# A change to a kernel

A Trainium2 kernel in Tile. Each change is traced through the code before it is run; then its result is given, and at the end why.

## The inputs

From the reference program:

~~~python
D_MODEL = 1024
BATCH = 1
SEQ = 512
DEPTH = 1
HEAD_DIM = 64
N_META = 16
BLOCK_Q = 128
SB_HEADS = 4
SP_HEADS = 4
IDX_HEADS = 8
IDX_DIM = 32
TOPK_MAX = 256
DF_HEADS = 4
N_BUCKETS = 32
MAX_DISTANCE = 128
N_BIAS_HEADS = SP_HEADS + DF_HEADS
D_FF = 2816
CONV_WIDTH = 3
EPS = 1e-6
NEG_INF = -1e30
SB_W = SB_HEADS * HEAD_DIM
SP_W = SP_HEADS * HEAD_DIM
DF_W = DF_HEADS * 2 * HEAD_DIM
SPLITS = (SB_W, SB_W, SB_W,
          SP_W, SP_W, SP_W,
          IDX_HEADS * IDX_DIM, IDX_DIM, IDX_HEADS,
          DF_W, DF_W, DF_W,
          D_MODEL, D_MODEL, D_MODEL)
D_IN = sum(SPLITS)
kernel_name = 'hybrid_gated_sb_dsa_diff_convglu'
_first_inputs = setup_inputs
_narrow_inputs = setup_inputs
~~~

The reference program's inputs, by name, type and shape:

~~~text
x: float32 [1, 512, 1024]
meta_tokens: float32 [16, 1024]
rel_bias: float32 [32, 8]
attn_norm: float32 [1, 1024]
w_in: float32 [1, 1024, 6440]
b_gate: float32 [1, 3072]
q_norm_sp: float32 [1, 64]
k_norm_sp: float32 [1, 64]
q_norm_df: float32 [1, 64]
k_norm_df: float32 [1, 64]
lam_q1: float32 [1, 64]
lam_k1: float32 [1, 64]
lam_q2: float32 [1, 64]
lam_k2: float32 [1, 64]
subln_df: float32 [1, 128]
w_br_sb: float32 [1, 256, 1024]
w_br_sp: float32 [1, 256, 1024]
w_br_df: float32 [1, 512, 1024]
w_out: float32 [1, 1024, 1024]
ffn_norm: float32 [1, 1024]
w_up: float32 [1, 1024, 5632]
conv_w: float32 [1, 3, 2816]
conv_b: float32 [1, 2816]
w_down: float32 [1, 2816, 1024]
~~~

## The kernel

This version passes the check below. Parts that the changes do not touch are left out, as marked.

~~~python
import math
from contextlib import ExitStack
import concourse.bass as bass
from concourse import mybir
from concourse.masks import make_identity
from concourse._compat import with_exitstack
F32 = mybir.dt.float32
F32R = mybir.dt.float32r
AF = mybir.ActivationFunctionType
OP = mybir.AluOpType
PSUM = bass.MemoryType.PSUM
DRAM = bass.MemoryType.DRAM
P = 128
D = 1024
T = 528
NM = 16
Q0 = 14
TQ = T - Q0
HQ = TQ - 256
TH = T // 2
DFF = 2816
NF = DFF // P
KT = D // P
TOPK = 132
ROUNDS = (TOPK + 7) // 8
# ... lines 26 to 32 stand in the diff
NPAR = C_LAM + 4 * 64
W_IX, W_QIX, W_UNIT, W_GATE = 0, 1, 3, 27
W_BR, W_OUT, W_UP, W_DN = 51, 59, 67, 111
NCHUNK = 133
DBG = {}
def nk(i):
    return NM + P * (i + 1)
@with_exitstack
def tile_kernel(ctx: ExitStack, tc, hT, wpk, par, relb, onehot, yT):
    nc = tc.nc
    V, S, G, PE = nc.vector, nc.scalar, nc.gpsimd, nc.tensor
    def dump(name, ap):
        if name in DBG:
            nc.sync.dma_start(DBG[name], ap)
    const = ctx.enter_context(tc.tile_pool(name="const", bufs=1))
    wp = ctx.enter_context(tc.tile_pool(name="wp", bufs=2))
    dram = ctx.enter_context(tc.tile_pool(name="dram", bufs=1, space=DRAM))
    ps = ctx.enter_context(tc.tile_pool(name="ps", bufs=1, space=PSUM))
    xstack = ExitStack()
    with tc.using_default_side("right"):
        xp = xstack.enter_context(tc.tile_pool(name="xp", bufs=1))
    att = ExitStack()
    ap_ = att.enter_context(tc.tile_pool(name="att", bufs=1))
    def psd():
        return ps.tile([P, 512], F32, tag="d", bufs=3, name="psd")
# ... lines 58 to 68 stand in the diff
    def pc(c):
        return prm[:, c:c + 1]
    ident = const.tile([P, P], F32, name="ident")
    make_identity(nc, ident)
    onesd = const.tile([P, P], F32, name="onesd")
    V.memset(onesd, -0.5 / D)
    ones2 = const.tile([P, P], F32, name="ones2")
    V.memset(ones2, -0.5 / 128)
    blk = const.tile([P, P], F32, name="blk")
    V.memset(blk, 0.0)
    V.memset(blk[0:64, 0:64], -0.5 / 64)
    V.memset(blk[64:128, 64:128], -0.5 / 64)
    eps = const.tile([P, 1], F32, name="eps")
    V.memset(eps, EPS)
    one = const.tile([P, 1], F32, name="one")
    V.memset(one, 1.0)
    cmask = const.tile([P, T], F32, name="cmask")
    G.memset(cmask, 0.0)
    G.affine_select(cmask, cmask, pattern=[[-1, T]], compare_op=OP.is_ge, fill=NEG, base=400,
                    channel_multiplier=1)
    smask = const.tile([P, P], F32, name="smask")
    G.memset(smask, 0.0)
    G.affine_select(smask, smask, pattern=[[-1, P]], compare_op=OP.is_gt, fill=NEG, base=0,
                    channel_multiplier=1)
    smeta = const.tile([2, NM], F32, name="smeta")
    G.memset(smeta, 0.0)
    G.affine_select(smeta, smeta, pattern=[[-1, NM]], compare_op=OP.is_gt, fill=NEG, base=Q0,
                    channel_multiplier=1)
    gq = const.tile([P, 2], F32, name="gq")
    V.tensor_scalar(gq[:, 0:1], pc(C_QSP), 0.125, None, OP.mult)
    V.tensor_scalar(gq[:, 1:2], pc(C_QDF), 0.125, None, OP.mult)
    gsub = const.tile([P, 1], F32, name="gsub")
    V.tensor_scalar(gsub, pc(C_SUB), 1.0 - LAM_INIT, None, OP.mult)
    lam = const.tile([P, 4], F32, name="lam")
    lt = const.tile([P, 2, 64], F32, name="lt")
    V.tensor_tensor(lt[:, 0], prm[:, C_LAM:C_LAM + 64], prm[:, C_LAM + 64:C_LAM + 128], OP.mult)
    V.tensor_tensor(lt[:, 1], prm[:, C_LAM + 128:C_LAM + 192], prm[:, C_LAM + 192:C_LAM + 256], OP.mult)
    V.reduce_sum(lam[:, 0:2], lt, axis=mybir.AxisListType.X)
    S.activation(lam[:, 2:4], lam[:, 0:2], AF.Exp)
    nlam = const.tile([P, 1], F32, name="nlam")
# ... lines 109 to 118 stand in the diff
            r = wp.tile([P, 8, P], F32, tag="raw", bufs=3, name=f"wr{k}")
            nc.sync.dma_start(r, wpk[k].rearrange("p (j c) -> p j c", c=P))
            wraw[k] = r
    def prep(k):
        if k is None or k in wsp:
            return
        load(k)
        r = wraw[k]
        wh = wp.tile([P, 8, P], F32R, tag="wh", bufs=2, name=f"wh{k}")
        wl = wp.tile([P, 8, P], F32R, tag="wl", bufs=2, name=f"wl{k}")
        S.copy(wh, r)
        V.tensor_tensor(wl, r, wh, OP.subtract)
        wsp[k] = (wh, wl)
# ... lines 132 to 188 stand in the diff
    def dense(k, evac, halves=HALQ, q0=Q0):
        prep(k)
        prep(after.get(k))
        for hf, (o, n) in enumerate(halves):
            d = psd()
            s0 = q0 + o
# ... lines 195 to 204 stand in the diff
        hh = tmp(F32R)
        S.copy(hh[:96, :n], raw[:96, :n])
# ... lines 207 to 220 stand in the diff
        ql = tmp(F32R)
        def ev_qix(hf, o, n, d):
            raw = tmp()
            V.tensor_tensor(raw[:, :n], d, rs[:, Q0 + o:Q0 + o + n], OP.mult)
            S.copy(qh[:, o:o + n], raw[:, :n])
            V.tensor_tensor(ql[:, o:o + n], raw[:, :n], qh[:, o:o + n], OP.subtract)
        dense(W_QIX + g, ev_qix)
# ... lines 228 to 254 stand in the diff
                V.max(m8, work[i])
# ... lines 256 to 272 stand in the diff
            if scale is None:
                V.tensor_tensor(raw[:, o:o + n], d, rs[:, r0:r0 + n], OP.mult)
            else:
# ... lines 276 to 359 stand in the diff
            S.activation(a[:m, o:o + w], st[:m, :w], AF.Abs)
            sts.append(st)
        S.activation(a[:m, :n], a[:m, :n], AF.Exp, scale=-1.0)
# ... lines 363 to 505 stand in the diff
        def ev(hf, o, n, d):
            V.tensor_tensor(g[:, m % 4, o:o + n], d, rs[:, Q0 + o:Q0 + o + n], OP.mult)
        dense(W_GATE + 8 * br + m, ev)
        G.tensor_scalar(g[:, m % 4], g[:, m % 4], pc(C_BG + 8 * br + m), None, OP.add)
# ... lines 510 to 525 stand in the diff
                mm3(d[:, :n], [(k, (m % per) * nkt + j, j) for j in range(nkt)],
                    lambda j: ys[j][0][:, o:o + n], lambda j: ys[j][1][:, o:o + n])
                V.tensor_tensor(g[:, o:o + n], g[:, o:o + n], d[:, :n], OP.mult)
# ... lines 529 to 567 stand in the diff
    uh = ffn.tile([P, KT, TQ], F32R, name="uh")
    ul = ffn.tile([P, KT, TQ], F32R, name="ul")
    rs2 = ffn.tile([P, TQ], F32, name="rs2")
# ... lines 571 to 577 stand in the diff
        prep(k)
        prep(after.get(k))
        for o, n in HALQ:
            d = psd()
            mm3(d[:, :n], [(k, j, j) for j in range(KT)], lambda kt: mh[:, kt, o:o + n],
                lambda kt: ml[:, kt, o:o + n])
            V.tensor_tensor(hm[:, m, o:o + n], hm[:, m, o:o + n], d[:, :n], OP.add)
        g = pc(C_FN + m)
        S.activation(uh[:, m], hm[:, m], AF.Copy, scale=g)
        V.scalar_tensor_tensor(ul[:, m], hm[:, m], g, uh[:, m], OP.mult, OP.subtract)
        sq = ss if m == 0 else ft()
        S.activation(sq, hm[:, m], AF.Square)
# ... lines 590 to 599 stand in the diff
    al = fa.tile([P, NF, 512], F32R, name="al")
# ... lines 601 to 611 stand in the diff
            V.tensor_tensor(g[:, o:o + n], d, rs2[:, o:o + n], OP.mult)
        up(W_UP + 2 * f, ev_g, HALQ)
        c = ft()
        S.activation(c[:, :512], g[:, 0:512], AF.Identity, bias=pc(C_CB + f), scale=pc(C_CW + f))
        for e in (1, 2):
            V.scalar_tensor_tensor(c[:, :512], g[:, e:e + 512], pc(C_CW + NF * e + f), c[:, :512], OP.mult, OP.add)
        S.activation(c[:, :512], c[:, :512], AF.Silu)
        a = ft()
        def ev_v(o, n, d):
            V.tensor_tensor(a[:, o - 2:o - 2 + n], d, rs2[:, o:o + n], OP.mult)
        up(W_UP + 2 * f + 1, ev_v, ((2, 256), (258, 256)))
        G.tensor_tensor(a[:, :512], a[:, :512], c[:, :512], OP.mult)
        S.copy(ah[:, f], a[:, :512])
        G.tensor_tensor(al[:, f], a[:, :512], ah[:, f], OP.subtract)
    for m in range(8):
        y = ft()
        d0, d1 = psd(), psd()
        e0, e1 = m * NF, (m + 1) * NF
        chunks = sorted({e // 8 for e in range(e0, e1)})
        for c in chunks:
            k = W_DN + c
            prep(k)
            prep(after.get(k))
            es = [e for e in range(e0, e1) if e // 8 == c]
            for hf, d in enumerate((d0, d1)):
                mm3(d[:, :256], [(k, e % 8, e - e0) for e in es],
                    lambda kt: ah[:, kt, 256 * hf:256 * hf + 256],
                    lambda kt: al[:, kt, 256 * hf:256 * hf + 256],
                    start=es[0] == e0, stop=es[-1] == e1 - 1)
        for hf, d in enumerate((d0, d1)):
# ... lines 642 to 644 left out
def layout(x, meta_tokens, rel_bias, attn_norm, w_in, b_gate, q_norm_sp, k_norm_sp, q_norm_df,
# ... lines 646 to 656 left out
    kix, wix = w[:, 1792:1824], w[:, 1824:1832]
    ix = np.concatenate([kix, kix, kix, wix, np.zeros((D, 24), f)], 1)
    chunks = [tiles(ix), tiles(w[:, 1536:1792])]
    for o, n in ((0, 256), (768, 256), (1832, 512)):
        for u in range(n // P):
            for c in range(3):
                chunks.append(tiles(w[:, o + c * n + u * P:o + c * n + (u + 1) * P]))
    chunks.append(tiles(w[:, 3368:]))
    for b in (w_br_sb, w_br_sp, w_br_df):
        t = tiles(A(b)[0])
        per = 8 // t.shape[2]
        chunks.append(t.reshape(8 // per, per, P, t.shape[2], P).transpose(0, 2, 1, 3, 4))
    chunks.append(tiles(A(w_out)[0]))
    t = tiles(A(w_up)[0])
    chunks.append(np.stack([t[:NF], t[NF:]], 1).reshape(2 * NF, P, KT, P))
    t = tiles(A(w_down)[0])
    chunks.append(t.transpose(0, 2, 1, 3).reshape(NF, 8, P, P).transpose(0, 2, 1, 3))
    wpk = np.concatenate([c.reshape(-1, P, 1024) for c in chunks], 0)
    assert wpk.shape[0] == NCHUNK
    cols = lambda a: A(a).reshape(-1, P).T
    two = lambda a: np.concatenate([A(a)[0], A(a)[0]])[:, None]
    lam = np.concatenate([A(a)[0] for a in (lam_q1, lam_k1, lam_q2, lam_k2)])
    par = np.concatenate([
        cols(attn_norm), cols(ffn_norm), cols(b_gate), two(q_norm_sp), two(k_norm_sp), two(q_norm_df),
        two(k_norm_df), cols(subln_df), cols(conv_b), cols(conv_w), np.broadcast_to(lam, (P, 256))], 1)
    assert par.shape[1] == NPAR
    rel = 527 - np.arange(NREL)
    n = np.maximum(rel, 0)
    large = 16 + (np.log(np.maximum(n, 1).astype(f) / f(16)) / f(math.log(8)) * f(16)).astype(np.int32)
    bucket = np.where(n < 16, n, np.minimum(large, 31))
    bucket = np.where(rel < 0, 32, bucket)
# ... lines 688 to 693 stand in the diff
    import numpy as _np
    import concourse.bacc as _bacc
    import concourse.tile as _tile
    from concourse.bass_utils import run_bass_kernel_spmd as _run
    arrays = layout(**inputs)
    nc = _bacc.Bacc("TRN2", target_bir_lowering=False, num_devices=1)
    args = [nc.dram_tensor(n, a.shape, mybir.dt.from_np(a.dtype), kind="ExternalInput").ap()
            for n, a in arrays.items()]
    out = nc.dram_tensor("yT", (D, 512), F32, kind="ExternalOutput").ap()
    with _tile.TileContext(nc) as tc:
        tile_kernel(tc, *args, out)
    r = _run(nc, [arrays], core_ids=[0])
    return _np.ascontiguousarray(r.results[0]["yT"].T)[None]
~~~

## The check

Each version is built for the chip and then run in the instruction-level simulator with its race detector on. The run must end, and the outputs must be finite and agree with the reference within bounds. A version can fail by a data race, a semaphore race, a deadlock, NaN or inf, wrong values, a read of memory that it has not written, or a refusal by the build. The simulator fills memory that was never written with NaN and refuses most reads of bytes that still belong to an earlier tile. Tile gives a tile its slot at its first write; tiles of one tag take their slots in the order in which the code first writes them, while other ready work may be reordered; a deadlock over slots is found when the kernel is built. The race detector takes semaphore waits and drains, with what follows from them, as order. Queue order serves between TensorE's matmuls and transposes, except in the row-tile case below; on another engine it does not order a compute instruction's write after an earlier compute instruction's read, whatever the distance. It also counts as data races, when nothing orders them, two engines on one PSUM bank and 32-partition quadrant, reads included; two matmuls from different row tiles of one tiling mode into one bank and quadrant; and two Pool instructions in which different Q7 cores both read or both write the same 16 partitions, the cores being counted from each operand's start partition. A wait on an engine's compute instruction covers its earlier compute instructions. Most reads of SBUF or PSUM bytes last written under another tensor's name are refused, padding included.

## Change 1, to the kernel above

~~~diff
--- before.py
+++ after.py
@@ -26,7 +26,7 @@
 NEG = -1e30
 EPS = 1e-6
 LAM_INIT = 0.8 - 0.6 * math.exp(-0.3 * 0)
-NREL = 655
+NREL = 656
 NB = 4
 C_AN, C_FN, C_BG, C_QSP, C_KSP, C_QDF, C_KDF, C_SUB, C_CB, C_CW, C_LAM = (
     0, 8, 16, 40, 41, 42, 43, 44, 45, 67, 133)
@@ -58,11 +58,45 @@
     def pss():
         return ps.tile([P, 512], F32, tag="s", bufs=2, name="pss")
     def pst():
-        return ps.tile([P, 512], F32, tag="t", bufs=1, name="pst")
+        return ps.tile([P, 512], F32, tag="t", bufs=2, name="pst")
     def psy():
-        return ps.tile([P, 512], F32, tag="y", bufs=2, name="psy")
+        return ps.tile([P, 512], F32, tag="y", bufs=1, name="psy")
+    caps = {"tmp": 13, "qk": 8, "v": 4, "y": 8, "W": 3, "pt": 6, "ptm": 4}
+    free = dict(caps)
+    def give(tag, n=1):
+        free[tag] += n
+        assert free[tag] <= caps[tag], tag
+    def take(tag, n=1):
+        free[tag] -= n
+        assert free[tag] >= 0, tag
+    def wait(tag, n=1):
+        while free[tag] < n:
+            yield 1
+        take(tag, n)
     def tmp(dt=F32):
-        return ap_.tile([P, T], dt, tag="tmp", bufs=12, name="tmp")
+        return ap_.tile([P, T], dt, tag="tmp", bufs=caps["tmp"], name="tmp")
+    def mm(*a, **k):
+        tc.keep_in_program_order(PE.matmul(*a, **k))
+    def transpose(out, x):
+        tc.keep_in_program_order(PE.transpose(out, x, ident[:x.shape[0], :x.shape[0]]))
+    streams = []
+    now = [0]
+    def spawn(gen, delay=1):
+        streams.append([gen, now[0] + delay])
+    def tick():
+        now[0] += 1
+        for s in list(streams):
+            if s[1] <= now[0]:
+                try:
+                    s[1] = now[0] + (next(s[0]) or 1)
+                except StopIteration:
+                    streams.remove(s)
+    def until(cond):
+        n = 0
+        while not cond():
+            tick()
+            n += 1
+            assert n < 10000, (free, now)
     S.preload_act_table_set("natural_log_exp_and_others")
     prm = const.tile([P, NPAR], F32, name="prm")
     nc.sync.dma_start(prm, par)
@@ -109,10 +143,12 @@
     V.tensor_tensor(nlam, lam[:, 3:4], lam[:, 2:3], OP.subtract)
     V.tensor_scalar(nlam, nlam, -LAM_INIT, None, OP.add)
     wraw, wsp = {}, {}
-    order = (list(range(W_UNIT + 6)) + list(range(W_GATE, W_GATE + 8))
-             + list(range(W_UNIT + 6, W_UNIT + 12)) + list(range(W_GATE + 8, W_GATE + 16))
-             + list(range(W_BR, W_BR + 4)) + list(range(W_UNIT + 12, W_GATE))
-             + list(range(W_GATE + 16, W_BR)) + list(range(W_BR + 4, NCHUNK)))
+    U = lambda u: [W_UNIT + 3 * u + e for e in range(3)]
+    GT = lambda br, m: [W_GATE + 8 * br + m + e for e in range(4)]
+    order = ([W_IX, W_QIX, W_QIX + 1] + U(0) + U(1) + GT(0, 0) + U(2) + U(3) + GT(0, 4) + U(4)
+             + [W_BR, W_BR + 1] + GT(1, 0) + U(5) + GT(1, 4) + U(6) + [W_BR + 2, W_BR + 3] + U(7)
+             + GT(2, 0) + GT(2, 4) + list(range(W_BR + 4, NCHUNK)))
+    assert sorted(order) == list(range(NCHUNK))
     after = dict(zip(order, order[1:]))
     def load(k):
         if k is not None and k not in wraw:
@@ -132,57 +168,71 @@
         load(after.get(after.get(k)))
     def mm3(out, prs, xh, xl, start=True, stop=True):
         n = len(prs)
+        c = 0
         for pas in range(3):
             for e, (k, j, kt) in enumerate(prs):
                 wh, wl = wsp[k]
                 w = wl if pas == 2 else wh
                 x = xl if pas == 1 else xh
-                PE.matmul(out, w[:, j, :], x(kt), start=start and pas == 0 and e == 0,
-                          stop=stop and pas == 2 and e == n - 1)
+                mm(out, w[:, j, :], x(kt), start=start and pas == 0 and e == 0,
+                   stop=stop and pas == 2 and e == n - 1)
+                c += 1
+                if c % 8 == 0:
+                    tick()
     HALF = ((0, TH), (TH, TH))
     HALQ = ((0, HQ), (HQ, 256))
     xh = xp.tile([P, KT, T], F32R, name="xh")
     xl = xp.tile([P, KT, T], F32R, name="xl")
     rs = const.tile([P, T], F32, name="rs")
     st0, st1 = pss(), pss()
-    load(0)
+    load(W_IX)
     for kt in range(KT):
         h = tmp()
         nc.sync.dma_start(h, hT[:, kt])
         sq = tmp()
         S.activation(sq, h, AF.Square)
         for (o, n), st in zip(HALF, (st0, st1)):
-            PE.matmul(st[:, :n], onesd, sq[:, o:o + n], start=kt == 0, stop=kt == KT - 1)
+            mm(st[:, :n], onesd, sq[:, o:o + n], start=kt == 0, stop=kt == KT - 1)
         S.activation(xh[:, kt], h, AF.Copy, scale=pc(C_AN + kt))
         V.scalar_tensor_tensor(xl[:, kt], h, pc(C_AN + kt), xh[:, kt], OP.mult, OP.subtract)
-        if kt == 0:
-            prep(0)
-            load(1)
-    def rstd(dst, st, n):
-        y0 = tmp()
-        a = tmp()
+        if kt == 1:
+            prep(W_IX)
+            load(W_QIX)
+    def rstd(dst, st, y0, a):
         S.activation(dst, st, AF.Ln, bias=eps, scale=-2.0)
-        S.activation(y0[:, :n], dst, AF.Exp, scale=-0.5)
-        G.tensor_tensor(a[:, :n], y0[:, :n], y0[:, :n], OP.mult)
-        V.scalar_tensor_tensor(a[:, :n], st, -0.5 * EPS, a[:, :n], OP.add, OP.mult)
-        V.scalar_tensor_tensor(dst, a[:, :n], 1.5, y0[:, :n], OP.add, OP.mult)
+        S.activation(y0, dst, AF.Exp, scale=-0.5)
+        G.tensor_tensor(a, y0, y0, OP.mult)
+        V.scalar_tensor_tensor(a, st, -0.5 * EPS, a, OP.add, OP.mult)
+        V.scalar_tensor_tensor(dst, a, 1.5, y0, OP.add, OP.mult)
+    y0, a0 = tmp(), tmp()
     for (o, n), st in zip(HALF, (st0, st1)):
-        rstd(rs[:, o:o + n], st[:, :n], n)
-    dump("rs", rs)
-    rb = ap_.tile([33, 8 * P], F32, tag="G", bufs=4, name="rb")
-    oh = ap_.tile([33, NREL], F32, tag="v", bufs=4, name="oh")
-    G.dma_start(rb, relb)
-    G.dma_start(oh, onehot)
+        rstd(rs[:, o:o + n], st[:, :n], y0[:, o:o + n], a0[:, o:o + n])
     gd = dram.tile([8, P, NREL], F32, name="gd")
-    for h in range(8):
-        for o, n in ((0, 328), (328, 327)):
-            st = pss()
-            PE.matmul(st[:, :n], rb[:, h * P:(h + 1) * P], oh[:, o:o + n], start=True, stop=True)
-            t = tmp()
-            S.copy(t[:, :n], st[:, :n])
-            G.dma_start(gd[h, :, o:o + n], t[:, :n])
+    def bias_stream():
+        rb = ap_.tile([97, 8 * P], F32, tag="G", bufs=4, name="rb")
+        rbs = ap_.tile([97, 8 * P], F32R, tag="G", bufs=4, name="rbs")
+        yield from wait("v", 2)
+        oh = ap_.tile([97, NREL], F32, tag="v", bufs=4, name="oh")
+        ohr = ap_.tile([97, NREL], F32R, tag="v", bufs=4, name="ohr")
+        G.dma_start(rb, relb)
+        G.dma_start(oh, onehot)
+        S.copy(ohr, oh)
+        S.copy(rbs, rb)
+        V.tensor_tensor(rbs[64:97], rb[64:97], rbs[64:97], OP.subtract)
+        yield 10
+        for h in range(8):
+            for o in (0, NREL // 2):
+                st = pst()
+                mm(st[:, :NREL // 2], rbs[:, h * P:(h + 1) * P], ohr[:, o:o + NREL // 2], start=True, stop=True)
+                yield from wait("tmp")
+                t = tmp()
+                S.copy(t[:, :NREL // 2], st[:, :NREL // 2])
+                G.dma_start(gd[h, :, o:o + NREL // 2], t[:, :NREL // 2])
+                give("tmp")
+                yield 2
+        give("v", 2)
     def bias_tile(h):
-        w = ap_.tile([P, T], F32, tag="W", bufs=3, name=f"W{h}")
+        w = ap_.tile([P, T], F32, tag="W", bufs=caps["W"], name=f"W{h}")
         g = gd[h]
         G.dma_start(w, bass.AP(g.tensor, g.offset + P - 1, [[NREL - 1, P], [1, T]]))
         return w
@@ -195,10 +245,13 @@
             mm3(d[:, :n], [(k, j, j) for j in range(KT)], lambda kt: xh[:, kt, s0:s0 + n],
                 lambda kt: xl[:, kt, s0:s0 + n])
             evac(hf, o, n, d[:, :n])
-    dense_t = lambda k, evac: dense(k, evac, HALF, 0)
-    kst = ap_.tile([96, T], F32R, tag="y", bufs=10, name="kst")
-    wix = tmp()
+    def dense_t(k, evac):
+        dense(k, evac, HALF, 0)
+    take("y")
+    kst = ap_.tile([96, T], F32R, tag="y", bufs=caps["y"], name="kst")
+    wix = ap_.tile([P, T], F32, tag="tmp", bufs=caps["tmp"], name="wix")
     wcol = ap_.tile([P, NB, 8], F32, tag="wcol", bufs=1, name="wcol")
+    take("tmp", 5)
     def ev_ix(hf, o, n, d):
         raw = tmp()
         V.tensor_tensor(raw[:, :n], d, rs[:, o:o + n], OP.mult)
@@ -207,14 +260,18 @@
         S.copy(kst[0:64, o:o + n], hh[0:64, :n])
         V.tensor_tensor(kst[64:96, o:o + n], raw[64:96, :n], hh[64:96, :n], OP.subtract)
         S.copy(wix[96:104, o:o + n], raw[96:104, :n])
-    dense_t(W_IX, ev_ix)
-    for i in range(NB):
+    def wcol_stream():
+        yield 4
         t = pst()
-        c0 = NM + P * i
-        PE.matmul(t[:, :8], wix[96:104, c0:c0 + P], ident[96:104, 96:104], start=True, stop=True)
-        V.tensor_copy(wcol[:, i], t[:, :8])
+        for i in range(NB):
+            c0 = NM + P * i
+            mm(t[:, 8 * i:8 * i + 8], wix[96:104, c0:c0 + P], ident[96:104, 96:104], start=True, stop=True)
+        V.tensor_copy(wcol, t[:, :8 * NB].rearrange("p (i j) -> p i j", j=8))
     def gtile(rows, dt, name):
         return ap_.tile([rows, 4, TQ], dt, tag="G", bufs=4, name=name)
+    spawn(bias_stream())
+    dense_t(W_IX, ev_ix)
+    spawn(wcol_stream())
     qst = [gtile(96, F32R, f"qst{g}") for g in range(2)]
     for g in range(2):
         qh = tmp(F32R)
@@ -228,27 +285,31 @@
         for j in range(4):
             for r, src in ((0, qh), (32, ql), (64, qh)):
                 G.dma_start(qst[g][r:r + 32, j, :], src[32 * j:32 * j + 32, :TQ])
+    give("tmp", 5)
     work = [ap_.tile([P, nk(i) + 4], F32, tag=f"work{i}", bufs=1, name=f"work{i}") for i in range(NB)]
     negs = [w[:, :nk(i)] for i, w in enumerate(work)]
+    picked = []
     def pieces(i):
         n = nk(i)
         return ((0, n),) if n <= 512 else ((0, n // 2), (n // 2, n // 2))
-    def topk_task():
+    def topk_stream():
+        yield 6
         for i in range(NB):
             c0 = 2 + P * i
             V.memset(work[i][:, nk(i):], -2e38)
             for j in range(8):
                 for o, n in pieces(i):
                     st = pss()
-                    PE.matmul(st[:, :n], qst[j // 4][:, j % 4, c0:c0 + P], kst[:, o:o + n],
-                              start=True, stop=True)
+                    mm(st[:, :n], qst[j // 4][:, j % 4, c0:c0 + P], kst[:, o:o + n], start=True, stop=True)
+                    yield from wait("tmp")
                     r = tmp()
                     S.activation(r[:, :n], st[:, :n], AF.Relu)
                     acc = cmask[:, 384 - P * i + o:384 - P * i + o + n] if j == 0 else work[i][:, o:o + n]
                     V.scalar_tensor_tensor(work[i][:, o:o + n], r[:, :n], wcol[:, i, j:j + 1], acc,
                                            OP.mult, OP.add)
-                if j % 4 == 3:
-                    yield
+                    give("tmp")
+                    yield 1
+        give("y")
         for r in range(ROUNDS):
             for i in range(NB):
                 m8 = ap_.tile([P, 8], F32, tag="m8", bufs=8, name="m8")
@@ -256,17 +317,63 @@
                 if r == ROUNDS - 1:
                     V.memset(m8[:, TOPK - 8 * r:], -2e38)
                 V.match_replace(work[i], m8, work[i], -3e38)
-            yield
+                yield 1
+            yield 2
         for i in range(NB):
             V.tensor_scalar(negs[i], negs[i], -3e38, NEG, OP.not_equal, OP.mult)
-        yield
-    def split(raw, n, name):
-        h = ap_.tile([P, T], F32R, tag="qk", bufs=8, name=name + "h")
-        l = ap_.tile([P, T], F32R, tag="qk", bufs=8, name=name + "l")
+        picked.append(1)
+    def headnorm(raw, n, gain, mat):
+        yield from wait("tmp", 4)
+        sq, r, y0, a = tmp(), tmp(), tmp(), tmp()
+        G.tensor_tensor(sq[:, :n], raw[:, :n], raw[:, :n], OP.mult)
+        yield 4
+        for o, w in (HALQ if n == TQ else HALF):
+            st = pst()
+            mm(st[:, :w], mat, sq[:, o:o + w], start=True, stop=True)
+            rstd(r[:, o:o + w], st[:, :w], y0[:, o:o + w], a[:, o:o + w])
+            yield 2
+        V.scalar_tensor_tensor(raw[:, :n], raw[:, :n], gain, r[:, :n], OP.mult, OP.mult)
+        give("tmp", 4)
+    def qk_stream(unit, e, raw, n, gain):
+        if gain is not None:
+            yield from headnorm(raw, n, gain, blk)
+        yield from wait("qk", 2)
+        h = ap_.tile([P, T], F32R, tag="qk", bufs=caps["qk"], name="qkh")
+        l = ap_.tile([P, T], F32R, tag="qk", bufs=caps["qk"], name="qkl")
         S.copy(h[:, :n], raw[:, :n])
         G.tensor_tensor(l[:, :n], raw[:, :n], h[:, :n], OP.subtract)
-        return h, l
-    def proj_raw(k, toks, scale=None):
+        give("tmp")
+        unit[e] = (h, l)
+    def v_stream(unit, raw, paired):
+        yield from wait("v", 2)
+        w = 192 if paired else P
+        vh = ap_.tile([P, 5, w], F32R, tag="v", bufs=caps["v"], name="vh")
+        vl = ap_.tile([P, 5, w], F32R, tag="v", bufs=caps["v"], name="vl")
+        def view(t, r, b0, b1):
+            if paired:
+                x = t[0:r, b0:b1]
+                return bass.AP(t.tensor, x.offset, x.ap[:2] + ((128, 2), (1, 64)))
+            return t[0:r, b0:b1]
+        def pview(t, r, nb):
+            x = t[0:r, :nb * P]
+            return x.rearrange("p (b h c) -> p b h c", h=2, c=64) if paired else x.rearrange("p (b c) -> p b c", c=P)
+        if paired:
+            G.memset(vh[:, :, 64:128].bitcast(F32), 0.0)
+            G.memset(vl[:, :, 64:128].bitcast(F32), 0.0)
+        yield 2
+        for r, b0, b1 in ((P, 1, 5), (NM, 0, 1)):
+            t = pst()
+            for b in range(b0, b1):
+                c0 = 0 if b == 0 else NM + P * (b - 1)
+                transpose(t[:r, (b - b0) * P:(b - b0 + 1) * P], raw[:, c0:c0 + r])
+            S.copy(view(vh, r, b0, b1), pview(t, r, b1 - b0))
+            V.tensor_tensor(view(vl, r, b0, b1), pview(t, r, b1 - b0), view(vh, r, b0, b1), OP.subtract)
+            yield 2
+        give("tmp")
+        unit["v"] = (vh, vl)
+    def proj(k, toks, scale=None):
+        until(lambda: free["tmp"] >= 1)
+        take("tmp")
         raw = tmp()
         def ev(hf, o, n, d):
             r0 = Q0 + o if toks == TQ else o
@@ -276,84 +383,78 @@
                 V.scalar_tensor_tensor(raw[:, o:o + n], d, scale, rs[:, r0:r0 + n], OP.mult, OP.mult)
         (dense if toks == TQ else dense_t)(k, ev)
         return raw
-    def headnorm(raw, n, gain, mat):
-        sq = tmp()
-        G.tensor_tensor(sq[:, :n], raw[:, :n], raw[:, :n], OP.mult)
-        r = tmp()
-        for o, w in (HALQ if n == TQ else HALF):
-            st = pss()
-            PE.matmul(st[:, :w], mat, sq[:, o:o + w], start=True, stop=True)
-            rstd(r[:, o:o + w], st[:, :w], w)
-        V.scalar_tensor_tensor(raw[:, :n], raw[:, :n], gain, r[:, :n], OP.mult, OP.mult)
-    def vsplit(raw, paired):
-        w = 192 if paired else P
-        vh = ap_.tile([P, 5, w], F32R, tag="v", bufs=4, name="vh")
-        vl = ap_.tile([P, 5, w], F32R, tag="v", bufs=4, name="vl")
-        def view(t, r, b0, b1):
-            if paired:
-                return bass.AP(t.tensor, t[0:r, b0:b1].offset, t[0:r, b0:b1].ap[:2] + ((128, 2), (1, 64)))
-            return t[0:r, b0:b1]
-        def pview(t, r, nb):
-            x = t[0:r, :nb * P]
-            return x.rearrange("p (b h c) -> p b h c", h=2, c=64) if paired else x.rearrange("p (b c) -> p b c", c=P)
-        if paired:
-            G.memset(vh[:, :, 64:128].bitcast(F32), 0.0)
-            G.memset(vl[:, :, 64:128].bitcast(F32), 0.0)
-        for r, b0, b1 in ((P, 1, 5), (NM, 0, 1)):
-            t = pst()
-            for b in range(b0, b1):
-                c0 = 0 if b == 0 else NM + P * (b - 1)
-                PE.transpose(t[:r, (b - b0) * P:(b - b0 + 1) * P], raw[:, c0:c0 + r], ident)
-            S.copy(view(vh, r, b0, b1), pview(t, r, b1 - b0))
-            V.tensor_tensor(view(vl, r, b0, b1), pview(t, r, b1 - b0), view(vh, r, b0, b1), OP.subtract)
-        return vh, vl
-    def scores(out, r0, qk, c0, m, o, n, stop=True):
-        qh, ql, kh, kl = qk
+    def scores(out, r0, unit, c0, m, o, n):
+        (qh, ql), (kh, kl) = unit["q"], unit["k"]
         rr = slice(r0, r0 + 64)
         for e, (a, b) in enumerate(((qh, kh), (ql, kh), (qh, kl))):
-            PE.matmul(out, a[rr, c0:c0 + m], b[rr, o:o + n], start=e == 0, stop=e == 2)
-    def softmax_scores(r0, qk, i, bias):
-        m, c0, n = (2, 0, NM) if i < 0 else (P, 2 + P * i, nk(i))
-        s = tmp()
+            mm(out, a[rr, c0:c0 + m], b[rr, o:o + n], start=e == 0, stop=e == 2)
+    def span(i):
+        return (2, 0, NM, ((0, NM),)) if i < 0 else (P, 2 + P * i, nk(i), pieces(i))
+    def wtile(i):
+        if i < 0:
+            return ap_.tile([2, NM], F32, tag="pm", bufs=8, name="pm")
+        return tmp()
+    def taketmp(i, n):
+        if i >= 0:
+            yield from wait("tmp", n)
+    def softmax_scores(s, sm, r0, unit, i, bias):
+        m, c0, n, pcs = span(i)
         mx = ap_.tile([P, 2], F32, tag="mx", bufs=6, name="mx")
-        sm = ap_.tile([P, 1], F32, tag="sm", bufs=8, name="sm")
-        pcs = ((0, NM),) if i < 0 else pieces(i)
         for e, (o, w) in enumerate(pcs):
             st = pss()
-            scores(st[:m, :w], r0, qk, c0, m, o, w)
-            V.tensor_tensor_reduce(s[:m, o:o + w], st[:m, :w], bias(i)[:m, o:o + w], -1.0,
+            scores(st[:m, :w], r0, unit, c0, m, o, w)
+            V.tensor_tensor_reduce(s[:m, o:o + w], st[:m, :w], bias[:m, o:o + w], -1.0,
                                    3e38 if e == 0 else mx[:m, e - 1:e], OP.add, OP.min, mx[:m, e:e + 1])
-        S.activation(s[:m, :n], s[:m, :n], AF.Exp, bias=mx[:m, len(pcs) - 1:len(pcs)], scale=-1.0,
-                     accum_out=sm[:m])
-        return s, sm, m, n
-    def weights_sp(r0, qk, i, bias):
-        s, sm, m, n = softmax_scores(r0, qk, i, bias)
-        r = ap_.tile([P, 1], F32, tag="sm", bufs=8, name="r")
-        V.reciprocal(r[:m], sm[:m])
-        V.tensor_scalar(s[:m, :n], s[:m, :n], r[:m], None, OP.mult)
+        S.activation(s[:m, :n], s[:m, :n], AF.Exp, bias=mx[:m, len(pcs) - 1:len(pcs)], scale=-1.0, accum_out=sm)
+    def weights_sp(unit, e, i):
+        m, c0, n, pcs = span(i)
+        wt = unit["W"][e]
+        yield from taketmp(i, 2)
+        s = wtile(i)
+        if i < 0:
+            b = wt[:, 400 - Q0:400 - Q0 + NM]
+        else:
+            b = tmp()
+            G.tensor_tensor(b[:, :n], wt[:, 384 - P * i:384 - P * i + n], negs[i], OP.add)
+            yield 2
+        r = ap_.tile([P, 2], F32, tag="r2", bufs=6, name="r2")
+        softmax_scores(s, r[:m, 0:1], 64 * e, unit, i, b)
+        V.reciprocal(r[:m, 1:2], r[:m, 0:1])
+        V.tensor_scalar(s[:m, :n], s[:m, :n], r[:m, 1:2], None, OP.mult)
+        if i >= 0:
+            give("tmp")
+        yield 1 if i < 0 else 2
         return s
-    def weights_df(qk, i, bias):
-        s1, sm1, m, n = softmax_scores(0, qk, i, bias)
-        s2, sm2, m, n = softmax_scores(64, qk, i, bias)
-        r = ap_.tile([P, 2], F32, tag="r2", bufs=4, name="r2")
-        V.reciprocal(r[:m, 0:1], sm1[:m])
-        V.reciprocal(r[:m, 1:2], sm2[:m])
-        V.tensor_tensor(r[:m, 1:2], r[:m, 1:2], nlam[:m], OP.mult)
-        G.tensor_scalar(s2[:m, :n], s2[:m, :n], r[:m, 1:2], None, OP.mult)
-        V.scalar_tensor_tensor(s1[:m, :n], s1[:m, :n], r[:m, 0:1], s2[:m, :n], OP.mult, OP.add)
+    def weights_df(unit, e, i):
+        m, c0, n, pcs = span(i)
+        wt = unit["W"][0]
+        b = wt[:, 400 - Q0:400 - Q0 + NM] if i < 0 else wt[:, 384 - P * i:384 - P * i + n]
+        yield from taketmp(i, 2)
+        s1, s2 = wtile(i), wtile(i)
+        r = ap_.tile([P, 4], F32, tag="r4", bufs=6, name="r4")
+        softmax_scores(s1, r[:m, 0:1], 0, unit, i, b)
+        yield 1 if i < 0 else 2
+        softmax_scores(s2, r[:m, 1:2], 64, unit, i, b)
+        V.reciprocal(r[:m, 2:4], r[:m, 0:2])
+        V.tensor_tensor(r[:m, 3:4], r[:m, 3:4], nlam[:m], OP.mult)
+        G.tensor_scalar(s2[:m, :n], s2[:m, :n], r[:m, 3:4], None, OP.mult)
+        V.scalar_tensor_tensor(s1[:m, :n], s1[:m, :n], r[:m, 2:3], s2[:m, :n], OP.mult, OP.add)
+        if i >= 0:
+            give("tmp")
+        yield 1 if i < 0 else 2
         return s1
     def rev(ap):
         pat = [tuple(x) for x in ap.ap]
         st, n = pat[-1]
         return bass.AP(ap.tensor, ap.offset + (n - 1) * st, pat[:-1] + [(-st, n)])
-    def weights_sb(r0, qk, i):
-        m, c0, n = (2, 0, NM) if i < 0 else (P, 2 + P * i, nk(i))
-        pcs = ((0, NM),) if i < 0 else pieces(i)
+    def weights_sb(unit, e, i):
+        m, c0, n, pcs = span(i)
+        yield from taketmp(i, 2)
+        a, c = wtile(i), wtile(i)
         sts = []
-        a = tmp()
         for o, w in pcs:
             st = pss()
-            scores(st[:m, :w], r0, qk, c0, m, o, w)
+            scores(st[:m, :w], 64 * e, unit, c0, m, o, w)
             if o + w == n:
                 dg = st[:m, w - NM:w] if i < 0 else st[:, w - P:w]
                 V.tensor_tensor(dg, dg, smeta if i < 0 else smask, OP.add)
@@ -363,143 +464,146 @@
         S.activation(a[:m, :n], a[:m, :n], AF.Ln, bias=one[:m])
         for (o, w), st in zip(pcs, sts):
             V.scalar_tensor_tensor(a[:m, o:o + w], st[:m, :w], 0.0, a[:m, o:o + w], OP.max, OP.add)
-        c = tmp()
         V.tensor_tensor_scan(rev(c[:m, :n]), one[:m].to_broadcast([m, n]), rev(a[:m, :n]), 0.0, OP.mult, OP.add)
         for (o, w), st in zip(pcs, sts):
             V.tensor_tensor(c[:m, o:o + w], st[:m, :w], c[:m, o:o + w], OP.subtract)
         S.activation(c[:m, :n], c[:m, :n], AF.Exp)
+        if i >= 0:
+            give("tmp")
+        yield 1 if i < 0 else 4
         return c
-    def pt_tile(rows, w, name):
-        if rows == NM:
-            return ap_.tile([NM, HQ], F32R, tag="ptm", bufs=4, name=name)
-        return ap_.tile([P, 512], F32R, tag="pt", bufs=6, name=name)
-    def transposed(ws, hf):
-        out = {}
-        def evac(t, rows, w):
-            th, tl = pt_tile(rows, w, "pth"), pt_tile(rows, w, "ptl")
-            S.copy(th[:, :w], t[:rows, :w])
-            V.tensor_tensor(tl[:, :w], t[:rows, :w], th[:, :w], OP.subtract)
-            return th, tl
-        def group(parts):
+    BLOCKS = ((-1, 0, 1), (2, 3))
+    GROUPS = (([(0, (0, 1)), (1, (1,))],),
+              ([(0, (2, 3)), (1, (2, 3))], [(2, (2, 3)), (3, (3,))]))
+    jobs = []
+    def weight_stream(unit, fn, heads):
+        while not ("q" in unit and "k" in unit):
+            yield 1
+        yield 4
+        for hf in range(2):
+            for e in range(heads):
+                ws = {}
+                for i in BLOCKS[hf]:
+                    ws[i] = yield from fn(unit, e, i)
+                jobs.append((unit, hf, e, heads, ws, now[0] + 4))
+        give("qk", 4)
+        for w in unit.get("W", ()):
+            give("W")
+        unit["weighted"] = True
+    def value_stream():
+        while True:
+            while not jobs:
+                yield 1
+            unit, hf, e, heads, ws, t0 = jobs.pop(0)
+            while now[0] < t0 or "v" not in unit:
+                yield 1
+            vh, vl = unit["v"]
+            tr = []
+            def evac(t, rows, w):
+                if rows == NM:
+                    th, tl = (ap_.tile([NM, HQ], F32R, tag="ptm", bufs=caps["ptm"], name="ptm") for _ in range(2))
+                else:
+                    th, tl = (ap_.tile([P, 512], F32R, tag="pt", bufs=caps["pt"], name="pt") for _ in range(2))
+                S.copy(th[:, :w], t[:rows, :w])
+                V.tensor_tensor(tl[:, :w], t[:rows, :w], th[:, :w], OP.subtract)
+                return th, tl
+            yield from wait("ptm", 2)
             t = pst()
             o = 0
-            where = []
-            for b, qs in parts:
-                where.append((b, o, qs))
-                for i in qs:
-                    PE.transpose(t[:, o:o + P], ws[i][:, NM + P * b:NM + P * (b + 1)], ident)
-                    o += P
-            th, tl = evac(t, P, o)
-            for b, o, qs in where:
-                w = P * len(qs)
-                out[b] = (th[:, o:o + w], tl[:, o:o + w], HALQ[hf][1] - w, w)
-        t = pst()
-        o = 0
-        for i in ((-1, 0, 1), (2, 3))[hf]:
-            m = 2 if i < 0 else P
-            PE.transpose(t[:NM, o:o + m], ws[i][:m, :NM], ident[:m, :m])
-            o += m
-        th, tl = evac(t, NM, o)
-        out[-1] = (th[:, :o], tl[:, :o], 0, o)
-        if hf == 0:
-            group([(0, (0, 1)), (1, (1,))])
-        else:
-            group([(0, (2, 3)), (1, (2, 3))])
-            group([(2, (2, 3)), (3, (3,))])
-        return out
-    def attend(y, tr, vh, vl, c, start, stop):
-        for e, b in enumerate(sorted(tr)):
-            th, tl, o, w = tr[b]
-            r = NM if b < 0 else P
-            for f, (v, t) in enumerate(((vh, th), (vl, th), (vh, tl))):
-                PE.matmul(y[:, o:o + w], v[:r, b + 1, c:c + P], t, start=start and e == 0 and f == 0,
-                          stop=stop and e == len(tr) - 1 and f == 2)
-    def ysplit(name):
-        return (ap_.tile([P, TQ], F32R, tag="y", bufs=10, name=name + "h"),
-                ap_.tile([P, TQ], F32R, tag="y", bufs=10, name=name + "l"))
-    def pair_task(kind, u, qk, v, out):
-        bms = {}
-        yh, yl = out
-        heads = []
-        if kind == "sp":
-            wt = [bias_tile(2 * u + e) for e in range(2)]
-        for hf in range(2):
-            y = psy()
-            for e in range(2):
-                ws = {}
-                for i in ((-1, 0, 1), (2, 3))[hf]:
-                    if kind == "sb":
-                        ws[i] = weights_sb(64 * e, qk, i)
-                    else:
-                        def bias(i, e=e):
-                            if i < 0:
-                                return wt[e][:, 400 - Q0:400 - Q0 + NM]
-                            return bm
-                        if i >= 0:
-                            bm = tmp()
-                            G.tensor_tensor(bm[:, :nk(i)], wt[e][:, 384 - P * i:384 - P * i + nk(i)], negs[i], OP.add)
-                        ws[i] = weights_sp(64 * e, qk, i, bias)
-                    yield
-                tr = transposed(ws, hf)
-                attend(y, tr, *v, 64 * e, e == 0, e == 1)
-                yield
-            o, w = HALQ[hf]
-            S.copy(yh[:, o:o + w], y[:, :w])
-            V.tensor_tensor(yl[:, o:o + w], y[:, :w], yh[:, o:o + w], OP.subtract)
-    def df_task(h, qk, v, out):
-        wt = bias_tile(4 + h)
-        def bias(i):
-            return wt[:, 400 - Q0:] if i < 0 else wt[:, 384 - P * i:]
-        yr = tmp()
-        for hf in range(2):
-            ws = {}
-            for i in ((-1, 0, 1), (2, 3))[hf]:
-                ws[i] = weights_df(qk, i, bias)
-                yield
-            tr = transposed(ws, hf)
-            y = psy()
-            attend(y, tr, *v, 0, True, True)
-            o, w = HALQ[hf]
-            S.copy(yr[:, o:o + w], y[:, :w])
-            yield
-        headnorm(yr, TQ, gsub, ones2)
-        yh, yl = out
+            for i in BLOCKS[hf]:
+                m = 2 if i < 0 else P
+                transpose(t[:NM, o:o + m], ws[i][:m, :NM])
+                o += m
+            th, tl = evac(t, NM, o)
+            tr.append((-1, th[:, :o], tl[:, :o], 0, o))
+            yield 1
+            npt = 2 * len(GROUPS[hf])
+            for parts in GROUPS[hf]:
+                yield from wait("pt", 2)
+                t = pst()
+                o = 0
+                where = []
+                for b, qs in parts:
+                    where.append((b, o, P * len(qs)))
+                    for i in qs:
+                        transpose(t[:, o:o + P], ws[i][:, NM + P * b:NM + P * (b + 1)])
+                        o += P
+                th, tl = evac(t, P, o)
+                for b, o, w in where:
+                    tr.append((b, th[:, o:o + w], tl[:, o:o + w], HALQ[hf][1] - w, w))
+                yield 2
+            give("tmp", 2)
+            yield 2
+            if e == 0:
+                y = psy()
+            for n, (b, th, tl, o, w) in enumerate(tr):
+                r = NM if b < 0 else P
+                for f, (v, t) in enumerate(((vh, th), (vl, th), (vh, tl))):
+                    mm(y[:, o:o + w], v[:r, b + 1, 64 * e:64 * e + P], t, start=e == 0 and n == 0 and f == 0,
+                       stop=e == heads - 1 and n == len(tr) - 1 and f == 2)
+                if n % 2:
+                    yield 1
+            give("pt", npt)
+            give("ptm", 2)
+            if e == heads - 1:
+                o, w = HALQ[hf]
+                if hf == 0:
+                    yield from wait("y", 2)
+                    unit["y"] = tuple(ap_.tile([P, TQ], F32R, tag="y", bufs=caps["y"], name="y") for _ in range(2))
+                    if heads == 1:
+                        yield from wait("tmp")
+                        unit["yr"] = tmp()
+                yh, yl = unit["y"]
+                if heads == 2:
+                    S.copy(yh[:, o:o + w], y[:, :w])
+                    V.tensor_tensor(yl[:, o:o + w], y[:, :w], yh[:, o:o + w], OP.subtract)
+                    if hf:
+                        unit["done"] = True
+                else:
+                    S.copy(unit["yr"][:, o:o + w], y[:, :w])
+                    if hf:
+                        spawn(subln_stream(unit))
+                if hf:
+                    give("v", 2)
+            yield 1
+    def subln_stream(unit):
+        yr = unit["yr"]
+        yield from headnorm(yr, TQ, gsub, ones2)
+        yh, yl = unit["y"]
         S.copy(yh, yr[:, :TQ])
         G.tensor_tensor(yl, yr[:, :TQ], yh, OP.subtract)
-        yield
-    tasks = []
-    def pump(n):
-        while n and tasks:
-            try:
-                next(tasks[0])
-                n -= 1
-            except StopIteration:
-                tasks.pop(0)
-    y_sb = [ysplit(f"ysb{u}") for u in range(2)]
-    bg = topk_task()
-    def slot(n=2, b=1):
-        for _ in range(b):
-            next(bg, None)
-        pump(n)
+        give("tmp")
+        unit["done"] = True
+    units = []
+    def after_unit(prev, gen):
+        while prev is not None and "weighted" not in prev:
+            yield 1
+        yield from gen
     def unit(kind, u):
         base = W_UNIT + 3 * {"sb": 0, "sp": 2, "df": 4}[kind] + 3 * u
-        slot()
-        q = proj_raw(base, TQ, 0.125 if kind == "sb" else None)
-        if kind != "sb":
-            headnorm(q, TQ, gq[:, 0:1] if kind == "sp" else gq[:, 1:2], blk)
-        qh, ql = split(q, TQ, "q")
-        slot()
-        kk = proj_raw(base + 1, T)
-        if kind != "sb":
-            headnorm(kk, T, pc(C_KSP) if kind == "sp" else pc(C_KDF), blk)
-        kh, kl = split(kk, T, "k")
-        slot()
-        vv = proj_raw(base + 2, T)
-        v = vsplit(vv, kind != "df")
-        return (qh, ql, kh, kl), v
+        me = {}
+        gains = {"sb": (None, None), "sp": (gq[:, 0:1], pc(C_KSP)), "df": (gq[:, 1:2], pc(C_KDF))}[kind]
+        q = proj(base, TQ, 0.125 if kind == "sb" else None)
+        spawn(qk_stream(me, "q", q, TQ, gains[0]))
+        kk = proj(base + 1, T)
+        spawn(qk_stream(me, "k", kk, T, gains[1]))
+        vv = proj(base + 2, T)
+        spawn(v_stream(me, vv, kind != "df"))
+        def run():
+            if kind == "sp":
+                while not picked:
+                    yield 1
+                yield from wait("W", 2)
+                me["W"] = [bias_tile(2 * u + e) for e in range(2)]
+            if kind == "df":
+                yield from wait("W", 1)
+                me["W"] = [bias_tile(4 + u)]
+            fn = {"sb": weights_sb, "sp": weights_sp, "df": weights_df}[kind]
+            yield from weight_stream(me, fn, 1 if kind == "df" else 2)
+        spawn(after_unit(units[-1] if units else None, run()))
+        units.append(me)
     gates = {}
     def gate(br, m):
-        slot()
         if m % 4 == 0:
             gates[br, m // 4] = gtile(P, F32, f"G{br}{m // 4}")
         g = gates[br, m // 4]
@@ -510,16 +614,16 @@
         if m % 4 == 3:
             S.activation(g, g, AF.Sigmoid)
             tc.keep_in_program_order(S.preload_act_table_set("natural_log_exp_and_others"))
-    def branch(br, ys):
+    def branch(br, us):
+        until(lambda: all("done" in u for u in us))
+        ys = [u["y"] for u in us]
         nkt = len(ys)
         per = 8 // nkt
         base = W_BR + (0, 2, 4)[br]
         for m in range(8):
             k = base + m // per
-            if m % per == 0:
-                slot()
-                prep(k)
-                prep(after.get(k))
+            prep(k)
+            prep(after.get(k))
             g = gates[br, m // 4][:, m % 4]
             for o, n in HALQ:
                 d = psd()
@@ -529,39 +633,37 @@
             if br:
                 a = gates[0, m // 4][:, m % 4]
                 G.tensor_tensor(a, a, g, OP.add)
-    for u in range(2):
-        qk, v = unit("sb", u)
-        tasks.append(pair_task("sb", u, qk, v, y_sb[u]))
-    for m in range(8):
+        give("y", 2 * len(us))
+    spawn(topk_stream())
+    spawn(value_stream())
+    unit("sb", 0)
+    unit("sb", 1)
+    for m in range(4):
         gate(0, m)
-    y_sp = [ysplit(f"ysp{u}") for u in range(2)]
-    for u in range(2):
-        qk, v = unit("sp", u)
-        if u == 0:
-            for _ in bg:
-                pass
-        tasks.append(pair_task("sp", u, qk, v, y_sp[u]))
-    pump(1000)
-    for m in range(8):
+    unit("sp", 0)
+    unit("sp", 1)
+    for m in range(4, 8):
+        gate(0, m)
+    unit("df", 0)
+    branch(0, units[0:2])
+    for m in range(4):
         gate(1, m)
-    branch(0, y_sb)
-    branch(1, y_sp)
-    y_df = []
-    for h in range(4):
-        qk, v = unit("df", h)
-        y_df.append(ysplit(f"ydf{h}"))
-        tasks.append(df_task(h, qk, v, y_df[h]))
+    unit("df", 1)
+    for m in range(4, 8):
+        gate(1, m)
+    unit("df", 2)
+    branch(1, units[2:4])
+    unit("df", 3)
     for m in range(8):
         gate(2, m)
-    pump(1000)
-    branch(2, y_df)
+    branch(2, units[4:8])
     mh = xp.tile([P, KT, TQ], F32R, tag="xh", name="mh")
     ml = xp.tile([P, KT, TQ], F32R, tag="xl", name="ml")
     for m in range(8):
         a = gates[0, m // 4][:, m % 4]
         S.copy(mh[:, m], a)
         V.tensor_tensor(ml[:, m], a, mh[:, m], OP.subtract)
-    dump("y_sb0", y_sb[0][0])
+    streams.clear()
     att.close()
     ffn = ctx.enter_context(tc.tile_pool(name="ffn", bufs=1))
     hm = ffn.tile([P, KT, TQ], F32, name="hm")
@@ -571,7 +673,6 @@
     ss = ffn.tile([P, TQ], F32, name="ss")
     def ft(dt=F32):
         return ffn.tile([P, TQ], dt, tag="ft", bufs=10, name="ft")
-    tmp = ft
     for m in range(8):
         nc.sync.dma_start(hm[:, m], hT[:, m, Q0:])
         k = W_OUT + m
@@ -590,10 +691,14 @@
         if m:
             G.tensor_tensor(ss, ss, sq, OP.add)
     xstack.close()
-    for o, n in HALQ:
-        st = pss()
-        PE.matmul(st[:, :n], onesd, ss[:, o:o + n], start=True, stop=True)
-        rstd(rs2[:, o:o + n], st[:, :n], n)
+    def ffn_norm():
+        yield 3
+        y0, a = ft(), ft()
+        for o, n in HALQ:
+            st = pst()
+            mm(st[:, :n], onesd, ss[:, o:o + n], start=True, stop=True)
+            rstd(rs2[:, o:o + n], st[:, :n], y0[:, o:o + n], a[:, o:o + n])
+    spawn(ffn_norm())
     with tc.using_default_side("right"):
         fa = ctx.enter_context(tc.tile_pool(name="fa", bufs=1))
     ah = fa.tile([P, NF, 512], F32R, name="ah")
@@ -601,11 +706,17 @@
     def up(k, evac, halves):
         prep(k)
         prep(after.get(k))
+        ds = []
         for o, n in halves:
             d = psd()
             mm3(d[:, :n], [(k, j, j) for j in range(KT)], lambda kt: uh[:, kt, o:o + n],
                 lambda kt: ul[:, kt, o:o + n])
-            evac(o, n, d[:, :n])
+            ds.append((o, n, d))
+            if k > W_UP:
+                evac(o, n, d[:, :n])
+        if k == W_UP:
+            for o, n, d in ds:
+                evac(o, n, d[:, :n])
     for f in range(NF):
         g = ft()
         def ev_g(o, n, d):
@@ -688,6 +799,8 @@
     onehot = (np.arange(33)[:, None] == bucket[None]).astype(f)
     rb = np.concatenate([A(rel_bias), np.full((1, 8), NEG, f)], 0)
     relb = np.repeat(rb[:, :, None], P, 2).reshape(33, 8 * P)
+    twice = lambda a: np.concatenate([a, np.zeros((31,) + a.shape[1:], f), a], 0)
+    relb, onehot = twice(relb), twice(onehot)
     c = np.ascontiguousarray
     return {"hT": hT, "wpk": c(wpk), "par": c(par), "relb": c(relb), "onehot": c(onehot)}
 def kernel(**inputs):
~~~

### Trace

1. Hunks in order.
   - NREL goes from 655 to 656.
   - PSUM tags: t 1→2, y 2→1. New counters `caps`/`free`, `mm`, `transpose`, and a `tick` stream scheduler.
   - New weight `order`.
   - `mm3` ticks every 8 matmuls.
   - `rstd` takes its scratch tiles.
   - `bias_stream` has 97-row F32R operands and writes `gd`.
   - `wcol_stream` puts four matmuls in one bank.
   - `topk_stream`, `headnorm`, `qk_stream`, `v_stream` and `proj` are rewritten.
   - Weight functions become generators with tags pm, r2 and r4.
   - `weight_stream`/`value_stream` replace the tasks.
   - `branch` and the main sequence change; `streams.clear()` is added.
   - `ffn_norm` becomes a stream; `up` delays the first evacuation.
   - `layout` doubles relb and onehot.

2. PSUM space: d 3 + s 2 + t 2 + y 1 = 8 banks, before and after. In SBUF, tmp gains one slot (2112 B) and y loses two (4224 B). The pm, r2 and r4 tiles are tiny. Net growth is not positive, so no sum is needed.

3. Bias table. `twice` gives 33 + 31 + 33 = 97 rows, matching `[97, 8 * P]` and `[97, NREL]`. Rows 33–63 are zeros sent by DMA, so they are written. `S.copy(rbs, rb)` fills all 97; then `rbs[64:97]` becomes rb minus its rounding, both inputs starting at partition 64, one quadrant. The one-hot is exact, so the sum is high plus low part. Columns: 0–327 and 328–655 cover 656. `bias_tile` reads p·655 + 127 + t = row p, column 127 − p + t: at p=0, t=527 column 654; at p=127, t=0 column 0. All are written and inside the tensor.

4. G slots (4): rb, rbs, qst0, qst1, then gates (0,0), (0,1), (1,0), (1,1), (2,0), (2,1). Could gate (0,0) need rb's slot while bias matmuls come later on the ordered PE? The stream starts at tick 1, yields 10, then makes 16 trips of 2 ticks, ending near tick 43. W_IX and two QIX give 18 ticks, six projections 36 more, so gate (0,0) is written after tick 54. Top-k scoring starts near tick 25 and takes 40 steps, so qst is read out before gate (1,0) at about tick 156. Gates 2 reuse the slots of gates 1, last read in `branch(1, ...)`, which stands before them. No cycle.

5. wcol. `wix[96:104]` is fully written by `ev_ix` before the stream wakes five ticks later. All four matmuls sit in row tile 96 of one bank, so row tiles do not mix there; the columns are 8i to 8i+8. Each `start` clears bits, not data, as the Trainium skill's PSUM page states, so earlier columns survive. One `tensor_copy` reads 32 written columns. First use is in `topk_stream`, spawned later with `yield 6`.

6. Top-k holds a PSUM slot over `yield from wait("tmp")`. Can this lock with `weights_sb`, which holds two s slots at i=3 (nk=528, two pieces of 264)? It needs tmp exhausted while top-k still scores. Scoring ends near tick 65; sb unit 0 starts weights near 40 and reaches i=3 of its second half near 64. Holdings then are a few raws plus two tmp per pending job, against 13. Exhaustion is not shown at that point. The overlap is narrow and remains a small risk.

7. tmp counts. Weights take 2 per block and give 1; the value stream gives 2 per job, which has two non-meta blocks in each half: balanced. `headnorm` takes and gives 4; `qk_stream` and `v_stream` give the raw. `yr` is taken once and given by `subln_stream`. Could raws starve `headnorm`? `branch` makes mm3 calls of 6 matmuls for nkt=2, no tick. By the wait in branch(1), up to nine df raws leave four slots: enough for one sp block pair at a time (peak 3), or one headnorm. sp weights run about ticks 170–245, df0's headnorm came before them. After sp, qk frees 8. No circular wait appears by this estimate, though exact interleaving is too long to run fully.

8. y tag: kst 1, then sb 4; top-k gives kst back, so sp fits in 8. df0 waits until branch(0) gives 4, and df2 until branch(1). Jobs are served in order, so sb finishes before branch(0)'s condition. v: bias takes 2 of 4 until about tick 43; sb0 gets the other two, sb1 follows. qk: eight tiles for two units, returned when weighted.

9. Value stream. Meta transposes fill 2+128+128=258 columns in half 0 and 256 in half 1; `ptm` reads exactly those. Half 0 group: 256+128=384 columns; half 1 groups: 512 and 384, inside one bank. The first y matmul (block −1) covers all columns of the half with `start`, then later blocks accumulate, including head 1 with offset 64: zeros beside values. PE order is kept by `keep_in_program_order`. With one y bank, the next half's matmul waits for `S.copy` and, in the two-head units, `V.tensor_tensor`, already emitted. S and V reads of one bank are serialised by Tile's bank tracking.

10. pm has 8 slots and no counter. Only half-0 jobs hold one each; tmp permits at most six pending jobs, half of them half 0 per unit, plus two in progress. It fits. In `weights_df` the softmax scalars `r[:m, 0:1]` and `r[:m, 1:2]` are written by `accum_out` before the reciprocals; r4 columns 2 and 3 come after both.

11. Weight order: U(0), U(1), GT(0,0), U(2), U(3), GT(0,4), U(4), W_BR pair, GT(1,0), U(5), GT(1,4), U(6), second pair, U(7), GT(2,·) matches the main calls one by one, so the two-slot wh/wl rotation never skips.

12. FFN. `ffn_norm` first runs at tick 1, yields 3, and acts at tick 4; the two mm3 of the first `up` give 6 ticks, and for `k == W_UP` evacuation comes after both. Thus `rs2` is written before `ev_g` reads it. Two psd of three are held. `streams.clear()` drops only the endless value stream: branch(2) has seen every unit done.

13. Forecast: no certain fault was found. The riskiest new access is the s slot top-k holds while waiting for tmp next to the two-slot `weights_sb`; the budget of 13 in `caps` with `yield from wait("tmp")` closes it as far as counted. A slot or counter hang is the leading alternative.

Verdict before the run: it passes the check (chance of passing: 73 in 100).

### Result

The version passed the check.

## Why change 1 passed

A near version read memory that it had not written, or went out of bounds:

~~~text
RuntimeError: Attempt to read data for sbuf tensor rs2_6766 (id: 884) accessed memory that's potentially conflicting with
  - G00_1160 (line 271, id: 173)
~~~

From that version to this one:

~~~diff
--- before.py
+++ after.py
@@ -693,5 +693,5 @@
     xstack.close()
     def ffn_norm():
-        yield 5
+        yield 3
         y0, a = ft(), ft()
         for o, n in HALQ:
@@ -707,9 +707,15 @@
         prep(k)
         prep(after.get(k))
+        ds = []
         for o, n in halves:
             d = psd()
             mm3(d[:, :n], [(k, j, j) for j in range(KT)], lambda kt: uh[:, kt, o:o + n],
                 lambda kt: ul[:, kt, o:o + n])
-            evac(o, n, d[:, :n])
+            ds.append((o, n, d))
+            if k > W_UP:
+                evac(o, n, d[:, :n])
+        if k == W_UP:
+            for o, n, d in ds:
+                evac(o, n, d[:, :n])
     for f in range(NF):
         g = ft()
~~~

The easiest place to break was the first read of `rs2`. `ffn_norm` is a spawned stream, so its instructions enter the program only when `tick()` reaches it. It first runs at tick 1 after the spawn, then `yield 3` puts the writes at tick 4. Each `mm3` over KT = 8 issues 24 matmuls and so gives 3 ticks. The two halves of the first `up` therefore end at tick 6.

`if k == W_UP:` runs both evacuations only after that. The single resume at tick 4 has by then written both HALQ ranges of `rs2`.

The near version called `evac(o, n, d[:, :n])` inside the loop. Its first `ev_g` was emitted after tick 3, while `yield 5` put the write at tick 6. The read came first in program order, with nothing written under that name, and the message reports `rs2` over bytes of `G00`. The deferral is the needed part: `yield 3` with evacuation inside the loop (not run) would still write at tick 4, after that read.

The rule comes from the message and the stated check: most reads of bytes last written under another name are refused.

On a chip. No chip run of this version is shown, and a pass in the simulator leaves that open.

The trace in hindsight. The forecast was right. Step 12 decided it: 3 ticks per half, the stream acting at tick 4, evacuation after tick 6; the recount agrees. Steps 6 and 7 rested on estimated interleavings for `tmp`, the PSUM tag "s" and the raws; the pass settles that no slot or counter hang occurs in this build. Step 13 ranked the held "s" slot as riskiest, while the near run failed at the `rs2` read that step 12 had closed.

To carry over. When a producer becomes a stream advanced by ticks, count the ticks emitted before the first consumer's instruction and compare them with the tick at which the stream writes, for the first consumer as well as the later ones.
